# A change to a kernel

A Trainium2 kernel in Tile. Each change is traced through the code before it is run; then its result is given, and at the end why.

## The inputs

From the reference program:

~~~python
D_MODEL = 1024
BATCH = 1
SEQ = 2048
DEPTH = 1
EPS = 1e-6
NEG_INF = -1e30
A_HEADS = 8
A_HEAD_DIM = 64
A_WIDTH = A_HEADS * A_HEAD_DIM
DILATED_PATTERNS = ((128, 1), (512, 4), (2048, 16))
A_BLOCK = 64
REL_BUCKETS = 32
REL_MAX_DISTANCE = 1024
B_HEADS = 8
B_Q_LORA = 256
B_KV_LORA = 128
B_QK_NOPE = 64
B_QK_ROPE = 32
B_V_DIM = 64
B_WIDTH = B_HEADS * B_V_DIM
ROPE_THETA = 10000.0
B_Q_BLOCK = 128
MIX_WIDTH = A_WIDTH + B_WIDTH
IN_PROJ_WIDTH = 3 * A_WIDTH + B_Q_LORA + B_KV_LORA + B_QK_ROPE
N_GROUPS = 4
EXPERTS_PER_GROUP = 8
N_EXPERTS = N_GROUPS * EXPERTS_PER_GROUP
TOP_K_IN_GROUP = 2
EXPERT_FF = 256
MOE_BLOCK = 128
kernel_name = "hymba_dilated_mla_hmoe_encoder"
_drawn_inputs = setup_inputs
def setup_inputs(seed: int = 0) -> dict:
    key = jax.random.key(seed)
    ks = jax.random.split(key, 24)
    f32 = jnp.float32
    nrm = lambda k, shape, fan_in: jax.random.normal(k, shape, f32) * (fan_in ** -0.5)
    gain = lambda k, shape: 1.0 + 0.02 * jax.random.normal(k, shape, f32)
    return {
        "x": jax.random.normal(ks[0], (BATCH, SEQ, D_MODEL), f32),
        "g_attn_norm": gain(ks[1], (DEPTH, D_MODEL)),
        "w_in": nrm(ks[2], (DEPTH, D_MODEL, IN_PROJ_WIDTH), D_MODEL),
        "rel_bias": 0.5 * jax.random.normal(ks[3], (REL_BUCKETS, A_HEADS), f32),
        "g_q_latent": gain(ks[4], (DEPTH, B_Q_LORA)),
        "w_q_up": nrm(ks[5], (DEPTH, B_Q_LORA, B_HEADS * (B_QK_NOPE + B_QK_ROPE)), B_Q_LORA),
        "g_kv_latent": gain(ks[6], (DEPTH, B_KV_LORA)),
        "w_kv_up": nrm(ks[7], (DEPTH, B_KV_LORA, B_HEADS * (B_QK_NOPE + B_V_DIM)), B_KV_LORA),
        "g_out_a": gain(ks[8], (DEPTH, A_WIDTH)),
        "g_out_b": gain(ks[9], (DEPTH, B_WIDTH)),
        "w_out": nrm(ks[10], (DEPTH, MIX_WIDTH, D_MODEL), MIX_WIDTH),
        "g_ffn_norm": gain(ks[11], (DEPTH, D_MODEL)),
        "w_router_group": nrm(ks[12], (DEPTH, D_MODEL, N_GROUPS), D_MODEL),
        "b_router_group": 0.01 * jax.random.normal(ks[13], (DEPTH, N_GROUPS), f32),
        "w_router_expert": nrm(ks[14], (DEPTH, D_MODEL, N_EXPERTS), D_MODEL),
        "b_router_expert": 0.01 * jax.random.normal(ks[15], (DEPTH, N_EXPERTS), f32),
        "w_gate": nrm(ks[16], (DEPTH, N_EXPERTS, D_MODEL, EXPERT_FF), D_MODEL),
        "w_up": nrm(ks[17], (DEPTH, N_EXPERTS, D_MODEL, EXPERT_FF), D_MODEL),
        "w_down": nrm(ks[18], (DEPTH, N_EXPERTS, EXPERT_FF, D_MODEL), EXPERT_FF),
        "g_final": gain(ks[19], (D_MODEL,)),
    }
def setup_inputs(seed=0):
    import zlib
    import numpy as np
    out = dict(_drawn_inputs(seed))
    spreads = {}
    factors = {'g_q_latent': 3.161,
     'g_out_a': 3.303,
     'g_out_b': 3.027,
     'g_ffn_norm': 2.773,
     'b_router_group': 5.816,
     'b_router_expert': 6.113,
     'g_final': 2.838}
    for name, (base, spread) in spreads.items():
        noise = np.random.default_rng([zlib.crc32(name.encode()), seed]).standard_normal(out[name].shape)
        drawn = base * np.exp(spread * noise) if base else spread * noise
        out[name] = __import__('jax').numpy.asarray(drawn.astype(out[name].dtype))
    for name, factor in factors.items():
        out[name] = (out[name] * factor).astype(out[name].dtype)
    return out
~~~

## The kernel

This version passes the check below. Parts that the changes do not touch are left out, as marked.

~~~python
import math
from contextlib import ExitStack
from itertools import chain
import numpy as np
import concourse.bass as bass
import concourse.tile as tile
from concourse import mybir
from concourse.ap import dram_disjoint_views
from concourse.masks import make_identity
F32 = mybir.dt.float32
F32R = mybir.dt.float32r
F16 = mybir.dt.float16
BF16 = mybir.dt.bfloat16
I32 = mybir.dt.int32
# ... lines 15 to 17 left out
PSUM = bass.MemoryType.PSUM
S, D = 2048, 1024
# ... lines 20 to 22 left out
E, FF = 32, 256
# ... lines 24 to 28 left out
class K:
    def __init__(self, tc, io, dram):
        self.tc, self.nc, self.io, self.dram = tc, tc.nc, io, dram
    def rsqrt(self, pool, out, ss, n, inv_n, name):
# ... lines 33 to 36 left out
        yi = y.bitcast(I32)
        nc.vector.tensor_single_scalar(t[:, 3].bitcast(I32), v.bitcast(I32), 1, op=ALU.logical_shift_right)
        nc.vector.tensor_scalar(yi, t[:, 3].bitcast(I32), -1.0, 1597463007.0, op0=ALU.mult, op1=ALU.add)
# ... lines 40 to 49 left out
    def consts(self, ctx):
        nc, tc, io = self.nc, self.tc, self.io
        self.cp = ctx.enter_context(tc.tile_pool(name="consts", bufs=1))
        self.ident = self.cp.tile([128, 128], F32, name="ident")
        make_identity(nc, self.ident)
        self.css = self.cp.tile([128, 2, NT], F32, name="css")
        self.vbs = self.cp.tile([128, 2], F32, name="vb_scale")
        self.RF = self.cp.tile([128, 68], F32, name="rf")
        self.idx = self.cp.tile([128, E], I32, name="eidx")
# ... lines 59 to 64 stand in the diff
        nc, tc, io, dr = self.nc, self.tc, self.io, self.dram
        x = io["x"][0].rearrange("(i c) d -> c i d", c=NT)
        w_in = io["w_in"][0].rearrange("(j p) n -> p j n", p=128)
        with ExitStack() as ctx:
            hp = ctx.enter_context(tc.tile_pool(name="hT", bufs=1))
            c3 = ExitStack()
            rawp = c3.enter_context(tc.tile_pool(name="p1raw", bufs=2, side="right"))
            sm = ctx.enter_context(tc.tile_pool(name="p1sm", bufs=2))
            ev = ctx.enter_context(tc.tile_pool(name="p1ev", bufs=2))
            hT = [hp.tile([128, 8, S], F32R, name="hT_hi"), hp.tile([128, 8, S], F32R, name="hT_lo")]
            sq = hp.tile([128, 1], F32, name="qkscale")
            nc.vector.memset(sq[0:64], 0.125)
            nc.vector.memset(sq[64:128], 1.0)
            vsc = hp.tile([128, 1], F32, name="va_scale")
            def split(hi, lo, src):
                nc.scalar.activation(hi, src, AF.Copy)
                nc.vector.tensor_sub(lo, src, hi)
# ... lines 82 to 88 left out
            PASS = ((0, 0), (0, 1), (1, 0))
            wp = ctx.enter_context(tc.tile_pool(name="p1w", bufs=1))
            pt = ctx.enter_context(tc.tile_pool(name="p1pt", bufs=2, space=PSUM))
            pm = ctx.enter_context(tc.tile_pool(name="p1pm", bufs=4, space=PSUM))
            c1, c4 = ExitStack(), ExitStack()
            cev = c4.enter_context(tc.tile_pool(name="p1cev", bufs=2, side="right"))
# ... lines 95 to 104 left out
            rope = cev.tile([128, 2, NT, 16], F32, name="rope", bufs=1)
            wraw = []
            for h in range(2):
# ... lines 108 to 110 left out
                wraw.append(rv)
            load_x(1)
            nc.scalar.dma_start(rope, io["rope"])
            def norm_x(c):
                xn = xns[c] = xp.tile([128, D], F32, name="xn", bufs=3)
                ss = sm.tile([128, 2], F32, name="ss")
                nc.scalar.activation(xn, xts[c], AF.Square, accum_out=ss[:, 0:1])
# ... lines 118 to 125 left out
            def stage_b(c):
                xn = xns.pop(c)
                for q in range(2):
                    ps = pt.tile([128, 4, 128], F32, name="pT")
                    for j in range(4):
                        nc.tensor.transpose(ps[:, j], xn[:, (4 * q + j) * 128:(4 * q + j + 1) * 128], self.ident)
                    sl = (slice(None), slice(4 * q, 4 * q + 4), slice(c * 128, c * 128 + 128))
                    nc.scalar.activation(hT[0][sl], ps, AF.Copy)
                    nc.vector.tensor_sub(hT[1][sl], ps, hT[0][sl])
            def stage_c(c):
# ... lines 136 to 142 left out
                cj = cev.tile([128, 256], BF16, name="c_junk")
                nc.scalar.activation(cj, ps[:, 0:256], AF.Square, accum_out=self.css[:, 0, c:c + 1])
                nc.scalar.activation(cj[:, 0:128], ps[:, 256:384], AF.Square, accum_out=self.css[:, 1, c:c + 1])
                cs = cev.tile([128, 416], F32, name="c_sb")
                nc.scalar.activation(cs, ps[:, :416], AF.Copy)
                t = cev.tile([128, 4, 16], F32, name="c_rope")
                x1, x2, co, si = cs[:, 384:400], cs[:, 400:416], rope[:, 0, c], rope[:, 1, c]
                for i, (u, v) in enumerate(((x1, co), (x2, si), (x1, si), (x2, co))):
                    nc.gpsimd.tensor_mul(t[:, i], u, v)
                nc.gpsimd.tensor_sub(x1, t[:, 0], t[:, 1])
                nc.gpsimd.tensor_add(x2, t[:, 2], t[:, 3])
# ... lines 154 to 159 stand in the diff
            split_c(1)
            stage_a(1)
            rs = norm_x(2)
            stage_c(0)
# ... lines 164 to 173 left out
            def split_job(i):
# ... lines 175 to 185 left out
                else:
                    for q in range(2):
                        src = r.rearrange("p (j q h n) -> p j q h n", j=8, q=2, h=2)[:, :, q]
                        dst = [t.rearrange("p (j h q n) -> p j h q n", j=8, h=2, q=2)[:, :, :, q] for t in w]
                        split(dst[0], dst[1], src)
                ws[i] = [t.rearrange("p (j n) -> p j n", j=8) for t in w]
            def vscale():
                am = sm.tile([128, 4], F32, name="vmax")
                for i in range(2):
# ... lines 195 to 200 stand in the diff
            tb = c1.enter_context(tc.tile_pool(name="p1tb", bufs=2, space=PSUM))
            tables = self.bias_tables(rawp, hT[0][:, :, 1280:2048], tb)
            vb = self.vb_scale(rawp, pt, sm)
            for c in range(NT):
# ... lines 205 to 228 left out
            vts = [ev.tile([128, 4, VW], F16, name=f"v_sb{i}", bufs=1) for i in range(2)]
            for t in vts:
                nc.vector.memset(t, 1.0)
            for i, (kind, g) in enumerate(jobs):
# ... lines 233 to 242 left out
                if kind == "v":
                    for c in range(NT):
                        ps = pm.tile([128, 512], F32, name="pm")
                        n = 0
                        for a, b in PASS:
# ... lines 248 to 253 left out
                        nc.scalar.activation(vt[:, :, 0:64], pv, AF.Copy, scale=vsc)
                        nc.vector.scalar_tensor_tensor(vt[:, :, 65:129], pv, vsc, vt[:, :, 0:64],
                                                       op0=ALU.mult, op1=ALU.subtract)
# ... lines 257 to 259 left out
                else:
                    for hh in range(2):
                        for n4 in range(4):
                            ps = pm.tile([128, 512], F32, name="pm")
                            n = 0
                            for a, b in PASS:
# ... lines 266 to 273 left out
                            nc.scalar.activation(qs[0], ps, AF.Copy, scale=sq)
                            nc.vector.scalar_tensor_tensor(qs[1], ps, sq, qs[0], op0=ALU.mult, op1=ALU.subtract)
                            for t in range(2):
                                nc.sync.dma_start(dr["qk"][2 * g + hh, t, :, n4 * 512:n4 * 512 + 512], qs[t].bitcast(F32))
    def pow2_scale(self, sm, psp, am, k, scale, inv_dram=None, inv=None):
        nc = self.nc
        m = sm.tile([128, 8], F32, name="p2")
        ps = psp.tile([128, 4, 128], F32, name="pT")
        nc.tensor.matmul(ps[:, 0, 0:2], self.ones, am[:, 0:2], start=True, stop=True)
# ... lines 283 to 285 left out
        nc.vector.tensor_mul(m[:, 6:7], am[:, 2:3], am[:, 2:3])
        nc.vector.scalar_tensor_tensor(m[:, 0:1], m[:, 0:1], k, m[:, 6:7], op0=ALU.mult, op1=ALU.mult)
        nc.vector.tensor_scalar(m[:, 1:2], m[:, 0:1], 1e-30, 1e30, op0=ALU.max, op1=ALU.min)
        mi = m.bitcast(I32)
        nc.vector.tensor_scalar(mi[:, 1:2], mi[:, 1:2], 1, None, op0=ALU.logical_shift_right)
        nc.vector.tensor_scalar(mi[:, 1:2], mi[:, 1:2], float(127 << 22), None, op0=ALU.add)
        nc.vector.tensor_single_scalar(mi[:, 2:3], mi[:, 1:2], 0x7F800000, op=ALU.bitwise_and)
        nc.vector.tensor_scalar(scale.bitcast(I32), mi[:, 2:3], -1.0, float((127 + 14 + 127) << 23),
                                op0=ALU.mult, op1=ALU.add)
        dst = mi[:, 3:4] if inv is None else inv.bitcast(I32)
# ... lines 296 to 299 left out
    def v_copies(self):
# ... lines 301 to 307 left out
        for e, i0 in enumerate((0, 6, 116, 122)):
# ... lines 309 to 317 left out
        for e, i0 in enumerate((0, 24, 80, 104)):
# ... lines 319 to 321 left out
    def vb_scale(self, pool, psp, sm):
# ... lines 323 to 327 left out
        am = self.cp.tile([128, 4], F32, name="vbmax")
        nc.vector.memset(am[:, 1:2], 0.0)
        yield
        nc.scalar.activation(j.rearrange("p (h n) -> p h n", h=8), w.rearrange("p (h n) -> p h n", h=8)[:, :, 64:128],
                             AF.Square, accum_out=am[:, 0:1])
        nc.vector.tensor_reduce(am[:, 2:3], g, axis=AX.X, op=ALU.max, apply_absolute_value=True)
        yield
        yield from self.pow2_scale(sm, psp, am, 128.0, self.vbs[:, 0:1], None, self.vbs[:, 1:2])
    def bias_tables(self, pool, hi, psp):
# ... lines 337 to 343 left out
        nc.vector.memset(rb, -1e30)
# ... lines 345 to 353 left out
        def table(src, n, dst):
            ps = psp.tile([128, 512], F32, name="pT")
            nc.tensor.matmul(ps[:8, :n], rbh, src, start=True, stop=False)
            nc.tensor.matmul(ps[:8, :n], rbl, src, start=False, stop=True)
# ... lines 358 to 368 left out
        for aa in range(4):
            src = v4[:, (3 - aa) * 96:(7 - aa) * 96]
            nc.sync.dma_start(AP(dr["r4"], aa * 3072, [[384, 8], [1, 384]]), src)
# ... lines 372 to 375 left out
    def pre3(self):
        nc, tc, dr = self.nc, self.tc, self.dram
        self.c_pre = ExitStack()
        self.pre = self.c_pre.enter_context(tc.tile_pool(name="p3pre", bufs=1, side="right"))
# ... lines 380 to 386 left out
    def pre4(self, step):
        nc, io = self.nc, self.io
        f = lambda t: t[:, 0:1536].rearrange("p (k n) -> p k n", k=2)
        if step == 0:
            self.wq = [f(self.pre.tile([128, S], F32R, name=n)) for n in ("QA16", "KA")]
            self.wqraw = f(self.pre.tile([128, S], F32R, name="KB").bitcast(F32))
            nc.sync.dma_start(self.wqraw, io["w_q_up"][0].rearrange("(k p) n -> p k n", p=128))
            nc.sync.dma_start(self.glat[:, 0:2], io["g_q_latent"][0].rearrange("(k p) -> p k", p=128))
            nc.sync.dma_start(self.glat[:, 2:3], io["g_kv_latent"].rearrange("a p -> p a"))
# ... lines 396 to 401 stand in the diff
    def pre_b(self, step):
        nc, io, dr = self.nc, self.io, self.dram
        if step == 0:
            self.raw2 = self.pre.tile([128, 8, 128], F32, name="t16")
            nc.sync.dma_start(self.raw2.rearrange("p h n -> p (h n)"), io["w_kv_up"][0])
        else:
# ... lines 408 to 410 left out
            t = self.pre.tile([128, S], F32R, name="KB").bitcast(F32)
# ... lines 412 to 414 left out
    def load_qk(self, h, pool):
        nc, dr = self.nc, self.dram
        QA = self.Qs[h, 16] = pool.tile([128, S], F32R, name="QA16")
        for t in range(2):
            nc.sync.dma_start(QA[64 * t:64 * t + 64].bitcast(F32), dr["qk"][h, t, 0:64])
        self.Ks[h] = [pool.tile([128, S], F32R, name=n) for n in ("KA", "KB")]
# ... lines 421 to 423 left out
    def phase3(self):
        nc, tc, io, dr = self.nc, self.tc, self.io, self.dram
        with ExitStack() as ctx:
            q1 = ctx.enter_context(tc.tile_pool(name="p3q", bufs=1))
            wk = ctx.enter_context(tc.tile_pool(name="p3w", bufs=3))
# ... lines 429 to 435 left out
            def perm_q(h, pat, r):
                if r == 0:
                    Qs[h, pat] = q1.tile([128, S], F32R, name=f"QA{pat}", bufs=1)
                Q, src = Qs[h, pat], Qs[h, 16]
                if pat == 1:
                    nc.scalar.activation(Q.rearrange("p (t c y) -> p t c y", c=16, y=8)[:, 4 * r:4 * r + 4],
                                         src.rearrange("p (c t y) -> p t c y", c=16, y=8)[:, 4 * r:4 * r + 4], AF.Copy)
                else:
                    nc.scalar.activation(
                        Q.rearrange("p (r t a y) -> p r t a y", r=4, t=4, a=4)[:, r],
                        src.rearrange("p (a r t y) -> p r t a y", a=4, r=4, t=4)[:, r], AF.Copy)
            def load_v(p):
                R = 8 * VW
                t = vp.tile([128, 63, 2, VW], F16, name="v")
                f = t.rearrange("p b h n -> p b (h n)")
                def ld(np_, b0, nb, src):
                    nc.sync.dma_start(f[:np_, b0:b0 + nb], AP(src, p * 2 * VW, [[R, np_], [np_ * R, nb], [1, 2 * VW]]))
# ... lines 453 to 483 left out
            SLOT = {(pat, w): n for pat in (16, 4, 1) for n, w in enumerate(w for p, ws in units if p == pat for w in ws)}
# ... lines 485 to 521 left out
            def qk(s):
                h, pat, ws = seq[s]
                Q = Qs[h, pat]
                KA, KB = Ks[h]
                ps = psS.tile([128, 512], F32, name="S")
# ... lines 527 to 535 left out
            def soft1(s):
# ... lines 537 to 542 left out
                for w in ws:
# ... lines 544 to 555 left out
                    nc.vector.tensor_tensor_reduce(
                        out, in0, tb, scale=-1.0, scalar=1e38, op0=ALU.add, op1=ALU.min,
                        accum_out=res[:, SLOT[pat, w], 65:66])
                    o += n
                d["sb"] = sb
            def soft2(s):
# ... lines 562 to 574 left out
                for i in range(nw):
                    dst = pp[:, i * n:i * n + n].rearrange("p (h a x) -> p h a x", h=2, a=na)
                    src = sb[:, i * n:i * n + n].rearrange("p (a h x) -> p h a x", h=2, a=na)
                    nc.gpsimd.tensor_sub(dst, src, res[:, s0 + i, 65:66, None, None].to_broadcast([128, 2, na, nx // 2]))
            def soft3(s):
                pp, n = state[s]["P"], state[s]["n"]
                nc.scalar.activation(pp[:, 0:n], pp[:, 0:n], AF.Exp, scale=-1.0)
            def trans(s):
# ... lines 583 to 585 left out
                hi = wk.tile([128, 4, 128], F16, name="phi", bufs=4)
                lo = wk.tile([128, 4, 128], F16, name="plo", bufs=4)
# ... lines 588 to 602 left out
                for b0, b1, nk in runs:
                    nc.scalar.activation(hi[:nk, b0:b1], ps[:nk, b0:b1], AF.Copy)
                d["T"] = (hi, lo, blocks, runs, ps)
            def low(s):
                hi, lo, _, runs, ps = state[s]["T"]
                for b0, b1, nk in runs:
                    nc.vector.tensor_sub(lo[:nk, b0:b1], ps[:nk, b0:b1], hi[:nk, b0:b1])
            def pv(s):
                h, pat, ws = seq[s]
                d = state.pop(s)
                hi, lo, blocks = d["T"][:3]
# ... lines 614 to 621 left out
                for wi, w in enumerate(ws):
                    bl = [x for x in blocks if x[0] == w]
                    o = ps[:, w0 + wi]
                    for n, (_, b, vb, nk) in enumerate(bl):
# ... lines 626 to 629 left out
                        nc.tensor.matmul(o, lo[:nk, b], V[:, 0:65], start=False, stop=last)
                if u == g1 - 1:
                    idx = SLOT[pat, units[g0][1][0]]
                    nc.scalar.activation(results(h, pat)[:, idx:idx + nw, 0:65], ps[:, :nw], AF.Copy)
# ... lines 634 to 636 left out
            for s in range(NS + 5):
# ... lines 638 to 661 left out
                if 0 <= s - 4 < NS:
                    low(s - 4)
                if 0 <= s - 5 < NS:
                    pv(s - 5)
# ... lines 666 to 691 stand in the diff
            psM = ctx.enter_context(tc.tile_pool(name="p4M", bufs=2, space=PSUM))
            psO = ctx.enter_context(tc.tile_pool(name="p4O", bufs=1, space=PSUM))
            psX = ctx.enter_context(tc.tile_pool(name="p4X", bufs=1, space=PSUM))
            mz = [pp.tile([128, 4, 97], F32, name=f"mz{i}") for i in range(2)]
# ... lines 696 to 698 left out
            def load_q(h):
                qraw[h] = self.slot(7 + h % 2, F32)[:, 0:NT * 96].rearrange("p (a b) -> p a b", a=NT)
                nc.sync.dma_start(qraw[h], dr["q"][h])
            def prep(h, i):
                d = QK[h % 2]
                n4 = i // 2
                sl = slice(512 * n4, 512 * n4 + 512)
                ps = psX.tile([128, 512], F32, name="X")
# ... lines 707 to 720 stand in the diff
                qt, kc = divmod(i, 4)
                if i == 0:
# ... lines 723 to 729 stand in the diff
                    nc.vector.tensor_reduce(mz[m % 2][:, qt, 96:97], part[m][:, qt], axis=AX.X, op=ALU.max)
            def mrow(m):
                h, n = divmod(m, 4)
# ... lines 733 to 740 stand in the diff
                h, n = divmod(m, 4)
                d = QK[h % 2]
                sl = slice(n * 512, n * 512 + 512)
                if j == 0:
                    state[s] = (psS.tile([128, 2, 512], F32, name="S"),)
# ... lines 746 to 760 stand in the diff
                nc.vector.tensor_sub(lo[:, :, 0:LV], p32[:, :, 0:LV], hi[:, :, 0:LV])
                nc.gpsimd.tensor_sub(lo[:, :, LV:512], p32[:, :, LV:512], hi[:, :, LV:512])
            def pv(s):
                m, kp = divmod(s, 8)
                h, n = divmod(m, 4)
                hi, lo, _ = state.pop(s)
# ... lines 767 to 769 left out
                for j in range(2):
                    kt = 2 * kp + j
                    V = VB[:, kt, h]
                    for qt in range(4):
                        q = slice(128 * qt, 128 * qt + 128)
                        c0 = 129 * qt
                        own = 129 if qt < 3 else 65
                        nc.tensor.matmul(o[:, c0:c0 + own], hi[:, j, q], V[:, 0:own], start=(kt == 0 and qt == 0),
# ... lines 778 to 781 left out
                        nc.tensor.matmul(o[:, c0:c0 + 65], lo[:, j, q], V[:, 0:65], start=False,
                                         stop=(kt == 15 and qt == 3), skip_group_check=True)
                if kp == 7:
                    os = wk.tile([128, 4, 129], F32, name="os", bufs=1)
                    nc.scalar.activation(os.rearrange("p a n -> p (a n)")[:, 0:452], o[:, 0:452], AF.Copy)
# ... lines 787 to 800 left out
            for s in range(NS + 2):
# ... lines 802 to 821 left out
                        preps = list(range(8))
                    self.ahead5(s - (HB - 1) * 32)
                elif s == NS:
                    lows(s - 1)
# ... lines 826 to 832 stand in the diff
        pq = ctx.enter_context(tc.tile_pool(name="p2q", bufs=2, space=PSUM))
        pv = ctx.enter_context(tc.tile_pool(name="p2v", bufs=1, space=PSUM))
        px = ctx.enter_context(tc.tile_pool(name="p2x", bufs=1, space=PSUM))
        wq = self.wq
        calls = {}
        def load_c(c):
            calls[c] = wk.tile([128, 384], F32, name="c", bufs=4)
            nc.sync.dma_start(calls[c], dr["c"][c, :, 0:384])
        raw2, cs, gkv = self.raw2, self.cs, self.glat[:, 2:3]
        kr = self.slot(8, F32)[:, 0:NT * 96].rearrange("p (a b) -> p a b", a=NT)
# ... lines 843 to 848 stand in the diff
        nc.gpsimd.memset(VB[:, :, :, 64:65], 1.0)
        cts, cns, qss = {}, {}, {}
        def stage_a1(c):
            cn = cns[c] = wk.tile([128, 384], F32, name="cn", bufs=2)
            cl = calls.pop(c)
            nc.scalar.activation(cn[:, 0:256], cl[:, 0:256], AF.Copy, scale=rs[:, 0, c:c + 1])
            nc.scalar.activation(cn[:, 256:384], cl[:, 256:384], AF.Copy, scale=rs[:, 1, c:c + 1])
            if c + 4 < NT:
                load_c(c + 4)
        def stage_a2(c):
            cn = cns.pop(c)
            ps = pt.tile([128, 4, 128], F32, name="pT")
# ... lines 861 to 863 left out
            sl = slice(128 * c, 128 * c + 128)
            nc.scalar.activation(cq[0], ps[:, 0:2], AF.Copy)
            nc.scalar.activation(ckvT[0][:, sl], ps[:, 2], AF.Copy)
            nc.vector.tensor_sub(cq[1], ps[:, 0:2], cq[0])
            nc.vector.tensor_sub(ckvT[1][:, sl], ps[:, 2], ckvT[0][:, sl])
            cts[c] = cq
        def stage_b(c):
            cq = cts.pop(c)
            ps = pq.tile([128, 2, 512], F32, name="pq")
            for half in range(2):
                n = 0
                for a, b in PASS:
                    for k in range(2):
                        nc.tensor.matmul(ps[:, half, 0:384], cq[a][:, k], wq[b][:, k, 384 * half:384 * half + 384],
# ... lines 878 to 880 left out
            for n, (a, b) in enumerate(PASS):
                nc.tensor.matmul(v, ckvT[a][:, 128 * c:128 * c + 128], wkv[b][:, :, 64:128], start=(n == 0), stop=(n == 2))
            q4 = ps[:, :, 0:384].rearrange("p b (h n) -> p b h n", h=4)
            qs = qss[c] = wk.tile([128, 2, 4, 96], F32, name="qs", bufs=2)
            nc.scalar.activation(qs[:, :, :, 0:64], q4[:, :, :, 0:64], AF.Copy)
            rt = wk.tile([128, 4, 8, 16], F32, name="rt")
            cb, sb = (cs[:, i, c][:, None, None, :].to_broadcast([128, 2, 4, 16]) for i in range(2))
            for i, (x, y) in enumerate(((64, cb), (80, sb), (64, sb), (80, cb))):
# ... lines 889 to 894 left out
            nc.scalar.activation(VB[:, c, :, 0:64], v, AF.Copy, scale=vsc)
            nc.vector.scalar_tensor_tensor(VB[:, c, :, 65:129], v, vsc, VB[:, c, :, 0:64], op0=ALU.mult, op1=ALU.subtract)
        def krows(n4):
            ps = pt.tile([128, 4, 128], F32, name="pT")
            for j in range(4):
# ... lines 900 to 931 stand in the diff
                stage_a1(c + 2)
            if c + 1 < NT:
                stage_a2(c + 1)
            stage_b(c)
# ... lines 936 to 943 stand in the diff
                kprep(c // 4)
        qprep(NT - 1)
    def open5(self):
        nc, tc, io, dr = self.nc, self.tc, self.io, self.dram
        self.c5, self.c5n = ExitStack(), ExitStack()
        p = self.c5.enter_context(tc.tile_pool(name="p5wo", bufs=1))
        def slot(i, dt=F32R):
            t = p.tile([128, 2048], F32R, name=f"s{i}")
            return t if dt == F32R else t.bitcast(dt)
        self.slot = slot
# ... lines 954 to 960 left out
    def ahead5(self, t):
        nc, tc, io, dr = self.nc, self.tc, self.io, self.dram
        wsrc = io["w_out"][0].rearrange("(a p j) n -> a p j n", a=2, p=128)
        hi, lo = self.wo
# ... lines 965 to 978 left out
        if t == -7:
            self.wraw5 = []
            for q in range(4):
                self.wraw5.append(self.slot(4 + q, F32).rearrange("p (a b) -> p a b", a=2))
                nc.sync.dma_start(self.wraw5[q], wsrc[q // 2, :, 2 * (q % 2):2 * (q % 2) + 2])
        if t == -4:
            nc.gpsimd.tensor_mul(self.wr, self.wr, self.gfp.to_broadcast([128, 8, 36]))
            nc.scalar.activation(self.wrs[:, :, 0:36], self.wr, AF.Copy)
# ... lines 987 to 994 left out
        if t >= -30:
            m1, m2, m3, sq = self.merge1, self.merge2, self.merge3, self.squares
            steps = {-28: [(self.load, 0), (self.load, 1), (self.load, 2)], -14: [(m1, 0)], -10: [(m1, 1)], -6: [(m1, 2)],
                     12: [(self.load_ob, 0), (self.load_ob, 1)], 17: [(m3, 0), (m3, 1)], 18: [(sq, 0), (sq, 1)],
                     19: [(self.rms, 0)], 20: [(self.load, 3), (self.load, 4)], 23: [(self.scale, 0)], 25: [(m1, 3)]}
            for f, c in steps.get(t, ()):
                f(c)
            for c, t0 in enumerate((-13, -9, -5, 26)):
                if 0 <= t - t0 < 5:
                    m2(c, [t - t0])
        if 2 <= t < 18:
            j, half = divmod(t - 2, 2)
            if t % 4 == 2:
                hi.append(self.slot(j // 2).rearrange("p (a b) -> p a b", a=2))
            g = self.gab[:, j // 4, j % 4:j % 4 + 1]
            n = slice(512 * half, 512 * half + 512)
            nc.scalar.activation(hi[j // 2][:, j % 2, n], self.wraw5[j // 2][:, j % 2, n], AF.Copy, scale=g)
        if 22 <= t < 30:
            j = t - 22
            if j % 2 == 0:
                lo.append(self.slot((8, 4, 5, 6)[j // 2]).rearrange("p (a b) -> p a b", a=2))
            g = self.gab[:, j // 4, j % 4:j % 4 + 1]
            nc.vector.scalar_tensor_tensor(lo[j // 2][:, j % 2], self.wraw5[j // 2][:, j % 2], g, hi[j // 2][:, j % 2],
                                           op0=ALU.mult, op1=ALU.subtract)
    def funcs5(self):
# ... lines 1020 to 1025 left out
        self.tab0 = p.tile([128, 16, 2], I32, name="tab0")
        wk = self.c5n.enter_context(tc.tile_pool(name="p5n", bufs=1, side="right"))
        sm = self.c5n.enter_context(tc.tile_pool(name="p5ns", bufs=3, side="right"))
# ... lines 1029 to 1100 left out
        def scale(c):
# ... lines 1102 to 1113 left out
        self.merge1, self.merge2, self.merge3, self.scale = merge1, merge2, merge3, scale
    def phase5(self):
        nc, tc, io, dr = self.nc, self.tc, self.io, self.dram
        PASS = ((0, 0), (0, 1), (1, 0))
# ... lines 1118 to 1126 left out
        sm = self.sm5 = self.c6.enter_context(tc.tile_pool(name="p5s", bufs=2))
        pr = self.c6.enter_context(tc.tile_pool(name="p5r", bufs=1, space=PSUM, side="right"))
        pgA = self.pgA = self.c6.enter_context(tc.tile_pool(name="p6g", bufs=1, space=PSUM, side="right"))
        with ExitStack() as ctx:
            ctx.push(self.c5n)
            wk = ctx.enter_context(tc.tile_pool(name="p5w", bufs=2))
# ... lines 1133 to 1136 left out
            pt = cps.enter_context(tc.tile_pool(name="p5t", bufs=2, space=PSUM))
# ... lines 1138 to 1140 left out
            merge1, merge2, merge3, scale = self.merge1, self.merge2, self.merge3, self.scale
# ... lines 1142 to 1151 left out
                    ps = pt.tile([128, 4, 128], F32, name="pT")
# ... lines 1153 to 1177 left out
                    nc.vector.tensor_add(x1, d["pt"].rearrange("p a b -> p (a b)"), x1)
                else:
                    n = slice(512 * half, 512 * half + 512)
                    nc.vector.tensor_add(x1[:, n], d["ps"][half], x1[:, n])
                if half != 0:
                    nc.sync.dma_start(dr["x1"][128 * c:128 * c + 128], x1)
            def square(c, half=None):
# ... lines 1185 to 1189 left out
                if half is None:
                    nc.scalar.activation(d["h2"].rearrange("p a b -> p (a b)"), d["x1"], AF.Square,
                                         accum_out=d["ssx"][:, 0:1])
                else:
                    nc.scalar.activation(d["ps"][half], d["x1"][:, 512 * half:512 * half + 512], AF.Square,
                                         accum_out=d["ssx"][:, half:half + 1])
# ... lines 1196 to 1207 left out
            def trans2(c, qs=(0, 1)):
# ... lines 1209 to 1212 left out
                for q in qs:
                    ps = pt.tile([128, 4, 128], F32, name="pT")
# ... lines 1215 to 1219 left out
                    hi, lo = st["hT"]
# ... lines 1221 to 1237 left out
            def logits(c):
                hi, lo = st.pop("hT")
# ... lines 1240 to 1256 left out
            def route(g):
                t0, N = GROUPS[g]
                L = LG.pop(g)[:, 0:N]
                V, T = nc.vector, sm.tile([128, 12, 4], F32, name="rt1", bufs=2)
                W = sm.tile([128, 6, 1 if N == 1 else 4, 32], F32, name=f"rt2_{N == 1:d}", bufs=1)[:, :, 0:N]
# ... lines 1262 to 1388 left out
            def choose():
# ... lines 1390 to 1392 left out
                W = sm.tile([128, 2, 32], F32, name="cho", bufs=1)
                I = sm.tile([128, 2, 2], I32, name="choi", bufs=1)
                key, sk = W[:, 0], W[:, 1, 0:8]
# ... lines 1396 to 1408 left out
            def bump():
# ... lines 1410 to 1412 left out
                W = sm.tile([128, 2, 32], F32, name="cho", bufs=1)[:, 0]
# ... lines 1414 to 1417 left out
            def finish():
# ... lines 1419 to 1422 left out
                W = sm.tile([128, 6, 1, 32], F32, name="rt2_1", bufs=1)[:, :, 0]
                I = sm.tile([128, 4, 32], I32, name="fini", bufs=1)
                key, sk = W[:, 0], W[:, 1]
# ... lines 1426 to 1548 left out
            def half_split(e, i, w, eng):
                m, half = divmod(i, 2)
                src = stages.pop((e, i))
                if m < 2:
                    hi, lo = (w[0][2 * b + half][:, :, m] for b in range(2))
                    src = src.rearrange("p (j n) -> p j n", j=4)
                else:
                    hi, lo = (t[:, half] for t in w[1])
# ... lines 1557 to 1568 left out
                    ps = pt.tile([128, 4, 128], F32, name="pT")
# ... lines 1570 to 1691 left out
            slot = self.slot
# ... lines 1693 to 1710 left out
            self.pp = [self.c0.enter_context(tc.tile_pool(name="p6" + name, bufs=bufs, space=PSUM))
# ... lines 1712 to 1755 left out
        ps = self.pp[3].tile([128, 2, 128], F32, name="ph")
# ... lines 1757 to 1765 left out
        ps = self.pp[1].tile([128, 2, 512], F32, name="pd")
        for half in range(2):
# ... lines 1768 to 1775 left out
    def moe(self):
        nc, tc, io, dr = self.nc, self.tc, self.io, self.dram
        PASS = ((0, 0), (0, 1), (1, 0))
        wsrc, tab, gather, slot = self.wsrc, self.tab, self.gather, self.slot
        c0, c1 = self.c0, ExitStack()
        with c0:
            rp = c1.enter_context(tc.tile_pool(name="p6r", bufs=2, side="right"))
            wk = c0.enter_context(tc.tile_pool(name="p6w", bufs=2))
            sm = c0.enter_context(tc.tile_pool(name="p6m", bufs=4))
            one = c0.enter_context(tc.tile_pool(name="p6o", bufs=1))
            pgB, _, pt, _ = self.pp
# ... lines 1787 to 1796 left out
            def split_piece(raw, dst, i, eng=nc.vector):
                m, half = divmod(i, 2)
                src = raw[m][:, 1024 * half:1024 * half + 1024]
                if m < 2:
                    hi, lo = (dst[0][2 * b + half][:, :, m] for b in range(2))
                    src = src.rearrange("p (j n) -> p j n", j=4)
                else:
                    hi, lo = (t[:, half] for t in dst[1])
# ... lines 1805 to 1818 left out
                    ps = pt.tile([128, 4, 128], F32, name="pT")
# ... lines 1820 to 1845 left out
            twos, ones = list(range(2, R2)), list(range(E - 1, max(R2, 2) - 1, -1))
# ... lines 1847 to 1950 left out
    def final(self):
        nc, tc, io, dr = self.nc, self.tc, self.io, self.dram
        out = io["out"][0].rearrange("(i c) d -> c i d", c=NT)
        with ExitStack() as ctx:
            wk = ctx.enter_context(tc.tile_pool(name="p7w", bufs=NT))
# ... lines 1956 to 1958 left out
            sm = ctx.enter_context(tc.tile_pool(name="p7s", bufs=4))
# ... lines 1960 to 1991 left out
    half, me = 16, 8
# ... lines 1993 to 2061 left out
~~~

## The check

Each version is built for the chip and then run in the instruction-level simulator with its race detector on. The run must end, and the outputs must be finite and agree with the reference within bounds. A version can fail by a data race, a semaphore race, a deadlock, NaN or inf, wrong values, a read of memory that it has not written, or a refusal by the build. The simulator fills memory that was never written with NaN and refuses most reads of bytes that still belong to an earlier tile. Tile gives a tile its slot at its first write; tiles of one tag take their slots in the order in which the code first writes them, while other ready work may be reordered; a deadlock over slots is found when the kernel is built. The race detector takes semaphore waits and drains, with what follows from them, as order. Queue order serves between TensorE's matmuls and transposes, except in the row-tile case below; on another engine it does not order a compute instruction's write after an earlier compute instruction's read, whatever the distance. It also counts as data races, when nothing orders them, two engines on one PSUM bank and 32-partition quadrant, reads included; two matmuls from different row tiles of one tiling mode into one bank and quadrant; and two Pool instructions in which different Q7 cores both read or both write the same 16 partitions, the cores being counted from each operand's start partition. A wait on an engine's compute instruction covers its earlier compute instructions. Most reads of SBUF or PSUM bytes last written under another tensor's name are refused, padding included.

## Change 1, to the kernel above

~~~diff
--- before.py
+++ after.py
@@ -59,6 +59,10 @@
         self.novf = self.cp.tile([128, 1], I32, name="novf")
         self.idx2 = self.cp.tile([128, 6], I32, name="eidx2")
         self.glat = self.cp.tile([128, 3], F32, name="glat")
+        self.mam = self.cp.tile([128, 6], F32, name="mla_norms")
+        self.mls = self.cp.tile([128, 3], F32, name="mla_scale")
+        self.ln64 = self.cp.tile([128, 1], F32, name="ln64")
+        nc.gpsimd.memset(self.ln64, math.log(64.0))
         self.ones = self.cp.tile([128, 128], F32, name="ones")
         nc.gpsimd.memset(self.ones, 1.0)
     def phase1(self):
@@ -154,6 +158,9 @@
                 nc.sync.dma_start(dr["c"][c], cs)
             def split_c(h):
                 split(wcv[0][:, 4 * h:4 * h + 4], wcv[1][:, 4 * h:4 * h + 4], wraw[h])
+                cj = cev.tile([128, 256], BF16, name="c_junk")
+                nc.scalar.activation(cj[:, 0:128].rearrange("p (j n) -> p j n", j=4), wraw[h][:, :, 384:416], AF.Square,
+                                     accum_out=self.mam[:, 3 + h:4 + h])
             stage_a(0)
             split_c(0)
             stage_b(0)
@@ -195,6 +202,7 @@
                     nc.scalar.activation(hT[0][:, :, 1792:], raws[i].rearrange("p (j n) -> p j n", j=8), AF.Square, accum_out=am[:, i:i + 1])
                     yield
                 nc.vector.tensor_reduce(am[:, 2:3], gb, axis=AX.X, op=ALU.max, apply_absolute_value=True)
+                nc.vector.tensor_copy(self.mam[:, 5:6], am[:, 2:3])
                 yield
                 yield from self.pow2_scale(sm, pt, am, float(D), vsc, dr["va_inv"])
             vs = vscale()
@@ -396,6 +404,7 @@
         else:
             k = step - 1
             g = self.glat[:, k:k + 1]
+            nc.scalar.activation(self.wq[1][:, k], self.wqraw[:, k], AF.Square, scale=g, accum_out=self.mam[:, k:k + 1])
             nc.scalar.activation(self.wq[0][:, k], self.wqraw[:, k], AF.Copy, scale=g)
             nc.vector.scalar_tensor_tensor(self.wq[1][:, k], self.wqraw[:, k], g, self.wq[0][:, k],
                                            op0=ALU.mult, op1=ALU.subtract)
@@ -666,26 +675,52 @@
                     h, u = divmod(s - 5, U)
                     if h % 2 and u in (3, 11, 19):
                         put(h // 2, {3: 16, 11: 1, 19: 4}[u])
+    def qk_scales(self, sm, psp):
+        nc = self.nc
+        V = nc.vector
+        t = sm.tile([128, 16], F32, name="qks", bufs=1)
+        ps = psp.tile([128, 4, 128], F32, name="pT")
+        nc.tensor.matmul(ps[:, 0, 0:6], self.ones, self.mam, start=True, stop=True)
+        V.tensor_copy(t[:, 0:6], ps[:, 0, 0:6])
+        g = self.mam[:, 5:6]
+        V.tensor_add(t[:, 6:7], t[:, 0:1], t[:, 1:2])
+        V.tensor_scalar(t[:, 6:7], t[:, 6:7], 256.0, None, op0=ALU.mult)
+        V.tensor_add(t[:, 7:8], t[:, 3:4], t[:, 4:5])
+        V.tensor_scalar(t[:, 7:8], t[:, 7:8], g, g, op0=ALU.mult, op1=ALU.mult)
+        V.tensor_scalar(t[:, 7:8], t[:, 7:8], 8.0, None, op0=ALU.mult)
+        V.tensor_add(t[:, 7:8], t[:, 7:8], t[:, 2:3])
+        V.tensor_scalar(t[:, 7:8], t[:, 7:8], 128.0, None, op0=ALU.mult)
+        V.tensor_scalar(t[:, 8:10], t[:, 6:8], 1e-30, 1e30, op0=ALU.max, op1=ALU.min)
+        ti = t.bitcast(I32)
+        V.tensor_scalar(ti[:, 8:10], ti[:, 8:10], 1, None, op0=ALU.logical_shift_right)
+        V.tensor_scalar(ti[:, 8:10], ti[:, 8:10], float(127 << 22), None, op0=ALU.add)
+        V.tensor_single_scalar(ti[:, 10:12], ti[:, 8:10], 0x7F800000, op=ALU.bitwise_and)
+        V.tensor_scalar(self.mls.bitcast(I32)[:, 0:2], ti[:, 10:12], -1.0, float((127 + 14 + 127) << 23),
+                        op0=ALU.mult, op1=ALU.add)
+        V.tensor_scalar(ti[:, 12:14], ti[:, 10:12], -float(14 << 23), None, op0=ALU.add)
+        V.tensor_scalar(self.mls[:, 2:3], t[:, 12:13], t[:, 13:14], 96 ** -0.5, op0=ALU.mult, op1=ALU.mult)
     def mla(self):
         nc, tc, io, dr = self.nc, self.tc, self.io, self.dram
-        SC = 96 ** -0.5
-        LN64 = math.log(64.0)
         LV = 256
         PASS = ((0, 0), (0, 1), (1, 0))
         with ExitStack() as ctx:
             self.open5()
             pq = ctx.enter_context(tc.tile_pool(name="p4q", bufs=1))
             pp = ctx.enter_context(tc.tile_pool(name="p4", bufs=1))
-            names = ("Qh", "Ql", "Kh", "Kl")
-            QK = [{n: self.slot(i) for i, n in enumerate(names)}, {n: pq.tile([128, S], F32R, name=n) for n in names}]
+            names = ("K1", "K2", "Q1", "Q2", "Q3")
+            QK = [{n: self.slot(i // 2, F16)[:, S * (i % 2):S * (i % 2) + S] for i, n in enumerate(names)},
+                  {n: pq.tile([128, S], F16, name=n) for n in names}]
+            K3 = pq.tile([128, S], F16, name="K3")
+            sq, sk, es = (self.mls[:, i:i + 1] for i in range(3))
             ckvT = [self.slot(4), self.slot(5)]
             wkv = self.slot(6).rearrange("p (a h n) -> p a h n", a=2, h=8)
             wkv = [wkv[:, 0], wkv[:, 1]]
             VB = pp.tile([128, NT, 8, VW], F16, name="VB")
             vsc, vinv = self.vbs[:, 0:1], self.vbs[:, 1:2]
-            sm = ctx.enter_context(tc.tile_pool(name="p4sm", bufs=2))
+            sm = self.sm4 = ctx.enter_context(tc.tile_pool(name="p4sm", bufs=2))
+            self.qlp = ctx.enter_context(tc.tile_pool(name="p4ql", bufs=2))
             with ExitStack() as c2:
-                self.mla_prep(c2, SC, PASS, VB, ckvT, wkv, QK, vsc)
+                self.mla_prep(c2, PASS, VB, ckvT, wkv, QK, K3, vsc)
             self.c_pre.close()
             wk = ctx.enter_context(tc.tile_pool(name="p4w", bufs=3))
             psS = ctx.enter_context(tc.tile_pool(name="p4S", bufs=2, space=PSUM))
@@ -707,14 +742,11 @@
                 if i % 2 == 0:
                     for n, (a, b) in enumerate(PASS):
                         nc.tensor.matmul(ps, wkv[b][:, h], ckvT[a][:, sl], start=(n == 0), stop=(n == 2))
-                    nc.scalar.activation(d["Kh"][0:64, sl], ps[0:64], AF.Copy)
-                    nc.vector.tensor_sub(d["Kl"][0:64, sl], ps[0:64], d["Kh"][0:64, sl])
+                    self.put_k(d, ps, sl)
                 else:
                     for j in range(4):
                         nc.tensor.transpose(ps[0:96, 128 * j:128 * j + 128], qraw[h][:, 4 * n4 + j], self.ident)
-                    nc.scalar.activation(d["Qh"][0:96, sl], ps[0:96], AF.Copy, scale=SC)
-                    nc.vector.scalar_tensor_tensor(d["Ql"][0:96, sl], ps[0:96], SC, d["Qh"][0:96, sl],
-                                                   op0=ALU.mult, op1=ALU.subtract)
+                    self.put_q(d, ps, sl)
             def maxpass(m, i):
                 h, n = divmod(m, 4)
                 d = QK[h % 2]
@@ -723,7 +755,7 @@
                     part[m] = sm.tile([128, 4, 4], F32, name="part")
                 ps = psM.tile([128, 512], F32, name="M")
                 q0 = n * 512 + qt * 128
-                nc.tensor.matmul(ps, d["Qh"][0:96, q0:q0 + 128], d["Kh"][0:96, kc * 512:kc * 512 + 512],
+                nc.tensor.matmul(ps, d["Q1"][0:96, q0:q0 + 128], d["K1"][0:96, kc * 512:kc * 512 + 512],
                                  start=True, stop=True)
                 nc.vector.tensor_reduce(part[m][:, qt, kc:kc + 1], ps, axis=AX.X, op=ALU.max)
                 if kc == 3:
@@ -733,8 +765,9 @@
                 ps = psX.tile([128, 512], F32, name="X")
                 for qt in range(4):
                     nc.tensor.transpose(ps[0:97, 128 * qt:128 * qt + 128], mz[m % 2][:, qt], self.ident)
-                nc.vector.tensor_scalar(QK[h % 2]["Qh"][96:97, n * 512:n * 512 + 512], ps[96:97], -1.0, LN64,
-                                        op0=ALU.mult, op1=ALU.add)
+                q3 = QK[h % 2]["Q3"][:, n * 512:n * 512 + 512]
+                nc.vector.tensor_scalar(q3[32:33], ps[96:97], -2.0 ** -15, None, op0=ALU.mult)
+                nc.scalar.activation(q3[96:97], ps[96:97], AF.Copy, scale=-2.0 ** -15)
             state = {}
             def scores(s, j):
                 m, kp = divmod(s, 8)
@@ -746,15 +779,18 @@
                 ps = state[s][0]
                 k0 = (2 * kp + j) * 128
                 kt = slice(k0, k0 + 128)
-                nc.tensor.matmul(ps[:, j], d["Kh"][0:97, kt], d["Qh"][0:97, sl], start=True, stop=False)
-                nc.tensor.matmul(ps[:, j], d["Kh"][0:96, kt], d["Ql"][0:96, sl], start=False, stop=False)
-                nc.tensor.matmul(ps[:, j], d["Kl"][0:96, kt], d["Qh"][0:96, sl], start=False, stop=True)
+                nc.tensor.matmul(ps[:, j], d["K1"][:, kt], d["Q1"][:, sl], start=True, stop=False)
+                nc.tensor.matmul(ps[:, j], d["K2"][:, kt], d["Q2"][:, sl], start=False, stop=False)
                 if j == 1:
+                    for i in range(2):
+                        r = slice(64 * i, 64 * i + 33)
+                        nc.tensor.matmul(ps[:, i], K3[r, k0 - 128 + 128 * i:k0 + 128 * i], d["Q3"][r, sl],
+                                         start=False, stop=True)
                     hi = wk.tile([128, 2, 512], F16, name="hi", bufs=4)
                     p32 = wk.tile([128, 2, 512], F32, name="p32")
                     lo = wk.tile([128, 2, 512], F16, name="lo", bufs=4)
-                    nc.scalar.activation(hi, ps, AF.Exp)
-                    nc.scalar.activation(p32, ps, AF.Exp)
+                    nc.scalar.activation(hi, ps, AF.Exp, scale=es, bias=self.ln64)
+                    nc.scalar.activation(p32, ps, AF.Exp, scale=es, bias=self.ln64)
                     state[s] = (hi, lo, p32)
             def lows(s):
                 hi, lo, p32 = state[s]
@@ -826,7 +862,22 @@
                 if s >= 3 and s % 2 == 1:
                     pv(s - 3)
                     pv(s - 2)
-    def mla_prep(self, ctx, SC, PASS, VB, ckvT, wkv, QK, vsc):
+    def put_k(self, d, ps, sl):
+        nc, sk = self.nc, self.mls[0:64, 1:2]
+        nc.scalar.activation(d["K1"][0:64, sl], ps[0:64], AF.Copy, scale=sk)
+        nc.vector.scalar_tensor_tensor(d["K2"][0:64, sl], ps[0:64], sk, d["K1"][0:64, sl], op0=ALU.mult, op1=ALU.subtract)
+        nc.sync.dma_start(d["K2"][64:128, sl], d["K1"][0:64, sl])
+    def put_q(self, d, ps, sl):
+        nc, sq = self.nc, self.mls[0:96, 0:1]
+        nc.scalar.activation(d["Q1"][0:96, sl], ps[0:96], AF.Copy, scale=sq)
+        ql = self.qlp.tile([128, 512], F16, name="ql")
+        nc.vector.scalar_tensor_tensor(ql[0:96], ps[0:96], sq, d["Q1"][0:96, sl], op0=ALU.mult, op1=ALU.subtract)
+        nc.sync.dma_start(d["Q2"][0:64, sl], d["Q1"][0:64, sl])
+        nc.sync.dma_start(d["Q1"][96:128, sl], d["Q1"][64:96, sl])
+        nc.sync.dma_start(d["Q2"][64:128, sl], ql[0:64])
+        nc.sync.dma_start(d["Q3"][0:32, sl], ql[64:96])
+        nc.sync.dma_start(d["Q3"][64:96, sl], ql[64:96])
+    def mla_prep(self, ctx, PASS, VB, ckvT, wkv, QK, K3, vsc):
         nc, tc, io, dr = self.nc, self.tc, self.io, self.dram
         wk = ctx.enter_context(tc.tile_pool(name="p2w", bufs=2))
         pt = ctx.enter_context(tc.tile_pool(name="p2t", bufs=2, space=PSUM))
@@ -843,6 +894,7 @@
         calls.update(enumerate(self.c4))
         nc.gpsimd.memset(kr[:, :, 0:64], 0.0)
         nc.sync.dma_start(kr[:, :, 64:96], AP(dr["c"], 384, [[416, 128], [128 * 416, NT], [1, 32]]))
+        nc.scalar.activation(wkv[1][:, :, 0:64], raw2[:, :, 0:64], AF.Square, scale=gkv, accum_out=self.mam[:, 2:3])
         nc.scalar.activation(wkv[0], raw2, AF.Copy, scale=gkv)
         nc.vector.scalar_tensor_tensor(wkv[1], raw2, gkv, wkv[0], op0=ALU.mult, op1=ALU.subtract)
         rs = self.css
@@ -900,32 +952,31 @@
                 nc.tensor.transpose(ps[0:96, j], kr[:, 4 * n4 + j], self.ident)
             sl = slice(512 * n4, 512 * n4 + 512)
             src = ps[64:96].rearrange("p a b -> p (a b)")
-            d = QK[0]
-            nc.scalar.activation(d["Kh"][64:96, sl], src, AF.Copy)
-            nc.vector.tensor_sub(d["Kl"][64:96, sl], src, d["Kh"][64:96, sl])
-            for n in ("Kh", "Kl"):
-                nc.gpsimd.tensor_copy(QK[1][n][64:96, sl], d[n][64:96, sl])
+            sk = self.mls[64:96, 1:2]
+            hi, lo = QK[0]["K1"][64:96, sl], QK[1]["Q2"][64:96, sl]
+            nc.scalar.activation(hi, src, AF.Copy, scale=sk)
+            nc.vector.scalar_tensor_tensor(lo, src, sk, hi, op0=ALU.mult, op1=ALU.subtract)
+            for d in QK:
+                nc.sync.dma_start(d["K1"][96:128, sl], lo)
+            for t, r in ((K3, 0), (K3, 64), (QK[1]["K1"], 64)):
+                nc.sync.dma_start(t[r:r + 32, sl], hi)
         def kprep(n4):
             sl = slice(512 * n4, 512 * n4 + 512)
             ps = pt.tile([128, 4, 128], F32, name="pT")
             pf = ps.rearrange("p a b -> p (a b)")
             for n, (a, b) in enumerate(PASS):
                 nc.tensor.matmul(pf, wkv[b][:, 0], ckvT[a][:, sl], start=(n == 0), stop=(n == 2))
-            nc.scalar.activation(QK[0]["Kh"][0:64, sl], pf[0:64], AF.Copy)
-            nc.vector.tensor_sub(QK[0]["Kl"][0:64, sl], pf[0:64], QK[0]["Kh"][0:64, sl])
+            self.put_k(QK[0], pf, sl)
         def qprep(c):
             if c % 4 == 0:
                 qss["ps"] = px.tile([128, 4, 128], F32, name="xq")
             ps = qss["ps"]
             nc.tensor.transpose(ps[0:96, c % 4], qss.pop(c)[:, 0, 0], self.ident)
             if c % 4 == 3:
-                sl = slice(128 * (c - 3), 128 * (c + 1))
-                pf = ps.rearrange("p a b -> p (a b)")
-                nc.scalar.activation(QK[0]["Qh"][0:96, sl], pf[0:96], AF.Copy, scale=SC)
-                nc.vector.scalar_tensor_tensor(QK[0]["Ql"][0:96, sl], pf[0:96], SC, QK[0]["Qh"][0:96, sl],
-                                               op0=ALU.mult, op1=ALU.subtract)
+                self.put_q(QK[0], ps.rearrange("p a b -> p (a b)"), slice(128 * (c - 3), 128 * (c + 1)))
         for c in range(2):
             stage_a1(c)
+        self.qk_scales(self.sm4, pt)
         stage_a2(0)
         for c in range(NT):
             if c + 2 < NT:
@@ -936,8 +987,8 @@
             if c >= 1:
                 qprep(c - 1)
             if c == 2:
-                for d in QK:
-                    nc.gpsimd.memset(d["Kh"][96:97].bitcast(F32), 1.0)
+                for r in (32, 96):
+                    nc.gpsimd.memset(K3[r:r + 1], 2.0 ** 15)
             if c in (4, 6, 8, 10):
                 krows(c // 2 - 2)
             if c % 4 == 3:
~~~

### Trace

1. The hunks, in order.
- `consts`: new `mam` [128,6], `mls` [128,3] and `ln64` [128,1] in the `consts` pool, with a Pool memset of `ln64`.
- `split_c`: one more `c_junk` tile (pool `p1cev`), and a Square accumulating into `mam[:, 3+h]`.
- `vscale`: a copy into `mam[:, 5:6]`.
- `pre4`: a Square into `wq[1][:, k]`, accumulating `mam[:, k]`, before `wq[1]` gets its real value.
- `qk_scales`: new; a `pT` PSUM tile, a `qks` tile, writes to `mls`.
- `mla`: QK becomes F16 with five names K1, K2, Q1, Q2, Q3, head parity 0 on `self.slot(i // 2, F16)` halves and parity 1 in `p4q`; new `K3`; new pool `p4ql`, bufs=2.
- `prep`, `maxpass`, `mrow`, `scores`: renamed operands, row 96 shift moved to `Q3`, extra 33-row matmuls, scaled Exp.
- `put_k`, `put_q`: new, with SBUF to SBUF DMAs on sync.
- `mla_prep`: Square into `wkv[1]`, new `krows`, `kprep`, `qprep`, a call to `qk_scales`, memsets on `K3`.

2. `mam` before its first read. The reader is `nc.tensor.matmul(ps[:, 0, 0:6], self.ones, self.mam, ...)`. Columns 3 and 4 come from `split_c(0)` and `split_c(1)`, both of which are called in phase 1. Column 5 comes from `vscale`. Columns 0 and 1 come from `pre4` with step 1 and 2 (`k = step - 1`); the calls are left out, but without both steps the two halves of `wq` would not exist. Column 2 is written in `mla_prep` before `qk_scales` is called. All six columns are covered on 128 partitions, under the name they are read by.

3. Scratch outputs. The Square in `pre4` writes `wq[1][:, k]` and the later `scalar_tensor_tensor` overwrites it; one tile, ScalarE then VectorE, which Tile tracks as a write after a write. The Square in `mla_prep` writes `wkv[1][:, :, 0:64]`, then `wkv[1]` is fully rewritten. Neither is read in between.

4. `qk_scales` arithmetic. `t[:, 6]` is the q bound and `t[:, 7]` the k bound; `8:10` is clamped, shifted, offset, masked. The products `-1.0 * x + (268 << 23)` act on multiples of 2^23, so the fp32 datapath is exact for them. `ti[:, 12:14] = exponent - (14 << 23)` is the inverse of `2^(14 + 127 + 127 - e)` in bits: the two exponents add to 254, so the product is 1. `es` is then the two inverses times 96^-0.5. Right.

5. Score decomposition. K1 holds k_hi in 0:96 and k_lo rope in 96:128; Q1 holds q_hi in 0:96 and q_hi rope again in 96:128. K2 holds k_lo nope and k_hi nope against Q2's q_hi nope and q_lo nope. K3 carries k_hi rope against q_lo rope in Q3, and a row of 2^15 against `-2^-15 * max`. The sum is hi*hi + lo*hi + hi*lo minus the max, all in scaled units, and `es` with `ln64` restores the exponent. The algebra closes.

6. Do the two 33-row matmuls collide? `r` is 0:33 for `ps[:, 0]` and 64:97 for `ps[:, 1]`. `ps` is [128, 2, 512] fp32, so each j is 2 KiB, one bank. The Trainium skill's PSUM page makes two row tiles collide only in one bank and quadrant; these are in different banks. The `start=False` matmuls add after the `start=True` one of the same bank. K3 rows 32 and 96 are memset, the others that these two matmuls read come by DMA. No fault.

7. Space. `p4q` had four 8 KiB tiles, 32 KiB; it now has five of 4 KiB plus K3 at 4 KiB, 24 KiB, and `p4ql` adds 2 KiB. The total shrinks.

8. The slot tiles. The helper is, in full:
`t = p.tile([128, 2048], F32R, name=f"s{i}")`
`return t if dt == F32R else t.bitcast(dt)`
and the pool is `tile_pool(name="p5wo", bufs=1)`. Question: do two calls with one `i` give one tile or two? Nothing is cached; each call makes another tile named `s{i}`. Other code relies on that: `ckvT = [self.slot(4), self.slot(5)]` is followed later by `self.slot(4 + q, F32)` for `wraw5`, and `load_q` calls `self.slot(7 + h % 2, F32)` anew per head, all but the first tile of a name a successor in the single slot. So tiles of one name take turns.

9. The new comprehension, by hand: i=0, K1: `slot(0)`, columns 0:2048 of tile s0-A. i=1, K2: `slot(0)` again, columns 2048:4096 of a second tile, s0-B. i=2, Q1: s1-A. i=3, Q2: s1-B. i=4, Q3: `slot(2)`, alone. The 0:2048 and 2048:4096 halves look like one 8 KiB tile shared, but A and B are separate tiles of one tag with one slot. The old code used indices 0 to 3, once each, so this did not arise.

10. Follow s0. The first head 0 `put_k` comes from `kprep(0)` at c=3:
`nc.scalar.activation(d["K1"][0:64, sl], ...)` writes A, which takes the slot.
`nc.vector.scalar_tensor_tensor(d["K2"][0:64, sl], ps[0:64], sk, d["K1"][0:64, sl], ...)` is B's first write, and it reads A.
B can get the slot only when A is released, and A's release depends on all accessors of A. This instruction is one of them. It therefore waits on a release that waits on it. `nc.sync.dma_start(d["K2"][64:128, sl], d["K1"][0:64, sl])` repeats the cycle.

11. Can reordering break it? No: the cycle lies inside one instruction's own operands. Could B be written first? B's first write needs K1 values already written to A, so A precedes it. Later readers tighten it: `maxpass` and `scores` read K1 for heads 0, 2, 4 and 6, and a K1 matmul and a K2 matmul accumulate into the same `ps`.

12. Same for s1: `put_q` writes Q1 (s1-A), then `nc.sync.dma_start(d["Q2"][0:64, sl], d["Q1"][0:64, sl])` reads s1-A and is the first write of s1-B. A second cycle of the same kind.

13. Remaining: parity 1 tiles are separate names in `p4q` and hold no such cycle. `krows` stages lo in `QK[1]["Q2"][64:96]`, overwritten only by head 1's `put_q`; Tile orders that. `mrow` writes start at partitions 32 and 96, a quadrant start each.

14. Weighing. The operands, norms, scales and PSUM use hold up. The slot cycle is certain on every schedule and is met while the kernel is built, before any simulated access, so it outranks anything at run time. The forecast is a deadlock over slots s0 and s1, found at the build.

Verdict before the run: it deadlocks (chance of passing: 3 in 100).

### Result

The version deadlocked.

~~~text
DeadlockException: Deadlock detected!
Tile s0_9263 (needed by I-9530, InstTensorScalarPtr from kernel.py::868) is waiting for a slot of tag 's0' (without tag= or offset=, a tile's tag is its name) of pool 'p5wo' (bufs=1); all of that tag's slots are held by s0_9262.
Tile pT_9585 (needed by I-9586, InstMatmult from kernel.py::952) is waiting for a slot of tag 'pT' (without tag= or offset=, a tile's tag is its name) of pool 'p2t' (bufs=2); all of that tag's slots are held by pT_9525, pT_9537.
If the tiles on a line above must be live at the same time, raise bufs= for their tag or give some of them another tag.
  line 2109, in kernel: with tile.TileContext(nc) as tc:
~~~

## Trying a fix

Step 10 found it: s0_9263 is the second `slot(0)` tile, needed by I-9530 at line 868, the K2 write of `put_k`; s0_9262 holds K1. The pT_9585 wait at line 952, in `krows`, follows. The repair needs one tile per pair, also for step 12's s1.

~~~diff
--- before.py
+++ after.py
@@ -709,5 +709,6 @@
             pp = ctx.enter_context(tc.tile_pool(name="p4", bufs=1))
             names = ("K1", "K2", "Q1", "Q2", "Q3")
-            QK = [{n: self.slot(i // 2, F16)[:, S * (i % 2):S * (i % 2) + S] for i, n in enumerate(names)},
+            pairs = [self.slot(i, F16) for i in range(3)]
+            QK = [{n: pairs[i // 2][:, S * (i % 2):S * (i % 2) + S] for i, n in enumerate(names)},
                   {n: pq.tile([128, S], F16, name=n) for n in names}]
             K3 = pq.tile([128, S], F16, name="K3")
~~~

K1 and K2 become disjoint halves of one s0 tile, Q1 and Q2 of one s1 tile, and Q3 keeps s2, so neither first write needs a second tile. Each half is 2048 F16, 4 KiB, and two fill the 8 KiB slot; space does not grow. The `w_out` tiles take the slots only after head 6. The main risk is a numeric or race fault that the build failure hid; the printed operands and row coverage hold up. Chance of passing: 82 in 100.

The patched version passed the check.

The pass confirms that one tile per pair closes the deadlock, the `s1` pair included, and that the check meets no second fault; the patched version was not run on a chip. The patch cures the fault and keeps the whole change, though K1 and K2 now leave `s0` together, as Q1 and Q2 leave `s1`. That `w_out` takes these slots only after head 6 rests partly on left-out lines.

## Why change 1 failed

The rule comes from the message and the helper: every `self.slot(i)` call makes a new tile of tag `s{i}`, and with `bufs=1` the next tile waits until all accessors of the one before are done. An instruction that writes the next tile and reads the one before can therefore never be placed.

Before the change the comprehension asked for `self.slot(i)` once per name, with indices 0 to 3, so no two of its operands shared a tag.

On a chip. The build stops while the instructions are being ordered, so no program exists and nothing reaches a chip.

The trace in hindsight. The forecast was right. Step 8, which saw that `slot` makes a new tile on each call, and step 10, which followed `put_k`'s second line, decided it; the message's `s0` line matches them.

Step 2 rests on left-out lines for the calls of `pre4` and for driving `vscale`. Step 12's `s1` cycle follows from the code, but the message lists only `s0` and `pT`, so the build does not show it. The patched version does not have it, because Q1 and Q2 both slice `pairs[1]`.

The pass of the patched version, which differs only in the slot lines, settles the checked doubts of steps 4 to 7 and 13 as far as the check goes.

To carry over. When a change packs two operands into halves of one buffer through a helper, check whether each call makes a new tile. For a tag with one slot (`bufs=1`), two tiles of that tag with one instruction writing the second while reading the first cannot be built. The same holds where a use of the first tile must come after a write of the second.
